# A change to a kernel

A Trainium2 kernel in Tile. Each change is traced through the code before it is run; then its result is given, and at the end why.

## The inputs

From the reference program:

~~~python
D_MODEL = 1024
BATCH = 1
SEQ = 256
DEPTH = 2
HEAD_DIM = 64
ROPE_THETA = 10000.0
NORM_EPS = 1e-6
D_FF = 4 * D_MODEL
Q_BLOCK = 128
A_HEADS = D_MODEL // (2 * HEAD_DIM)
IDX_HEADS = 4
DSA_TOPK = 256
B_HEADS = D_MODEL // (2 * HEAD_DIM)
B_KV_GROUPS = 2
CMP_BLOCK = 32
CMP_STRIDE = 16
CMP_HIDDEN = 256
SLC_BLOCK = 64
SLC_TOPN = 16
WINDOW = 512
C_HEADS = D_MODEL // (2 * HEAD_DIM)
EVEN_SPLITS = (A_HEADS * HEAD_DIM, HEAD_DIM, HEAD_DIM, IDX_HEADS * HEAD_DIM, HEAD_DIM, IDX_HEADS, B_HEADS * HEAD_DIM, 6 * B_KV_GROUPS * HEAD_DIM, 3 * B_HEADS)
EVEN_IN = sum(EVEN_SPLITS)
EVEN_MIX = (A_HEADS + B_HEADS) * HEAD_DIM
ODD_MIX = C_HEADS * 2 * HEAD_DIM
ODD_IN = 3 * ODD_MIX
N_MIXERS = 2
N_POOL_LAYERS = (DEPTH + 1) // 2
N_MOBA_LAYERS = DEPTH // 2
POOL_WINDOWS = (2, 4, 8, 16)
N_POOL_GROUPS = len(POOL_WINDOWS)
POOL_GROUP = D_MODEL // N_POOL_GROUPS
N_HEADS = D_MODEL // HEAD_DIM
MOBA_BLOCK = 256
MOBA_TOPK = 3
Q_CHUNK = 128
NUM_BUCKETS = 32
EPS = 1e-6
def setup_inputs(seed=0):
    out = dict(first_inputs(seed))
    for name, value in second_inputs(seed + 1).items():
        if name != "x":
            out[name + "_2"] = value
    return out
def setup_inputs(seed=0):
    import zlib
    import numpy as np
    out = dict(_drawn_inputs(seed))
    spreads = {}
    factors = {'even_cmp_pe': 8.0,
     'odd_lambda': 8.0,
     'norm_mix_2': 8.0,
     'norm_mlp_2': 4.654,
     'pool_scale_2': 4.25,
     'norm_final_2': 7.892,
     'rel_bias_2': 4.937}
    for name, (base, spread) in spreads.items():
        noise = np.random.default_rng([zlib.crc32(name.encode()), seed]).standard_normal(out[name].shape)
        drawn = base * np.exp(spread * noise) if base else spread * noise
        out[name] = jnp.asarray(drawn.astype(out[name].dtype))
    for name, factor in factors.items():
        out[name] = (out[name] * factor).astype(out[name].dtype)
    return out
~~~

## The kernel

This version passes the check below. Parts that the changes do not touch are left out, as marked.

~~~python
import math
from collections import deque
from contextlib import ExitStack
import concourse.bass as bass
import concourse.tile as tile
from concourse import mybir
from concourse._compat import with_exitstack
F32 = mybir.dt.float32
F32R = mybir.dt.float32r
BF16 = mybir.dt.bfloat16
I32 = mybir.dt.int32
AF = mybir.ActivationFunctionType
ALU = mybir.AluOpType
AX = mybir.AxisListType
D = 1024
T = 256
NK = 8
EPS = 1e-6
NEG = -1e30
LAMBDA_INIT = 0.8 - 0.6 * math.exp(-0.3)
C0_W = 476
K_ID, K_C, K_S, K_CM, K_M2, K_DG, K_BM = 0, 128, 256, 384, 414, 798, 926
K_END = 934
V_MIX0, V_MIX1, V_MLP0, V_MLP1, V_FIN, V_MIX0B, V_MIX1B, V_MLP0B, V_MLP1B, V_PS, V_FINB = range(11)
PIECE, PIECE_ATT, RAW_RING, WP_RING = 1024, 512, 4, 3
AHEAD = 2
SUMS_AT, ROWS_AT, HID_AT, HOOK_AT = 8, 4, 10, 8
F_TOPK = 2.4
F_NSA, F_DSA = (0.45, 0.45), (0.7, 0.7)
F_DIFF0, F_DIFF1 = (0.7, 0.7), (0.6, 0.6)
F_MOBA0, F_MOBA1 = (0.8, 0.8), (0.6, 0.6)
class Background:
    def __init__(self):
        self.q = []
    def add(self, gen, front=False):
        e = [gen, 0.0]
        self.q.insert(0 if front else len(self.q), e)
        return e
    def elapse(self, us):
        for e in self.q:
            e[1] -= us
    def step(self):
        e = next((e for e in self.q if e[1] <= 0), None)
        if e is None:
            e = min(self.q, key=lambda e: e[1])
            self.elapse(e[1])
        e[1] = 0.0
        try:
            v = next(e[0])
        except StopIteration:
            self.q = [o for o in self.q if o is not e]
            return 0.0
        if v < 0:
            e[1] = -v
            return 0.0
        self.elapse(v)
        e[1] = 0.0
        return v
    def fill(self, us):
        while us > 0 and self.q:
            us -= self.step()
    def finish(self, e=None):
        while self.q if e is None else any(o is e for o in self.q):
            self.step()
@with_exitstack
def two_blocks_kernel(ctx: ExitStack, tc: tile.TileContext, A, out):
    nc = tc.nc
    ctx.enter_context(tc.manual_schedule())
    pool = lambda name, bufs, **k: ctx.enter_context(tc.tile_pool(name=name, bufs=bufs, **k))
    const = pool("const", 1)
    big = pool("big", 1)
    rawp = pool("rawp", RAW_RING)
    wp = pool("wp", WP_RING)
    gp = pool("gp", 2)
    work = pool("work", 15)
    small = pool("small", 4)
    PS = bass.MemoryType.PSUM
    acc_p = pool("acc_p", 4, space=PS)
    mm_p = pool("mm_p", 2, space=PS)
    tp_p = pool("tp_p", 1, space=PS)
    pv_p = pool("pv_p", 1, space=PS)
    dram = pool("dram", 1, space=bass.MemoryType.DRAM)
    V, S, G, PE = nc.vector, nc.scalar, nc.gpsimd, nc.tensor
    bg = Background()
    fill = bg.fill
    def act(o, i, func=AF.Copy, **k):
        S.activation(o, i, func, **k)
    def tt(o, a, b, op, eng=None):
        (eng or V).tensor_tensor(o, a, b, op=op)
    def stt(o, a, s, b, op0, op1, **k):
        V.scalar_tensor_tensor(o, a, s, b, op0=op0, op1=op1, **k)
    def ts(o, a, s0, s1, op0, op1=None):
        if op1 is None:
            V.tensor_scalar(o, a, s0, None, op0=op0)
        else:
            V.tensor_scalar(o, a, s0, s1, op0=op0, op1=op1)
    def w2k(dt=F32, n=512, name="w2k"):
        return work.tile([128, n], dt, tag="w2k", name=name)
    def sm(n, tag, bufs=4):
        return small.tile([128, n], F32, tag=tag, bufs=bufs, name=tag)
    def att(n, name, dt=F32):
        return big.tile([128, n], dt, tag=name, name=name)
    def mm(ps, a, b, start, stop):
        PE.matmul(ps, a, b, start=start, stop=stop, skip_group_check=True)
    def mm3(ps, a, b, first, last):
        mm(ps, a[0], b[0], first, False)
        mm(ps, a[0], b[1], False, False)
        mm(ps, a[1], b[0], False, last)
    x = big.tile([128, NK, T], F32, name="x")
    xh = big.tile([128, NK, T + 2], F32R, name="xh")
    xl = big.tile([128, NK, T + 2], F32R, name="xl")
    vecs = const.tile([128, 11, 8], F32, name="vecs")
    kc = const.tile([128, K_END], F32, name="kc")
# ... lines 114 to 117 left out
    ones = const.tile([128, 128], F32, name="ones")
    ident16 = const.tile([128, 128], BF16, name="ident16")
    diag16 = const.tile([128, 128], BF16, name="diag16")
    pet = const.tile([128, 2, 16], F32, name="pet")
    w2t = const.tile([128, 2, 2, 64], F32, name="w2t")
    subg = const.tile([128, 1], F32, name="subg")
    bmod = const.tile([128, 96], F32, name="bmod")
    ccol = const.tile([128, 8], F32, name="ccol")
    cact = const.tile([128, D], F32, name="cact")
    mod = const.tile([128, 96], F32, name="mod")
    items = []
    def want(key, ap, n=2048):
        items.append((key, ap, n))
    for c, n in ((0, C0_W), (1, 512), (3, 256), (None, 0), (2, 512), (4, 512)):
        if c is None:
# ... lines 133 to 139 left out
    def want_mlp(name, up, down, o):
        for s in range(16 + AHEAD):
            if s < 16:
                want((name, "u", s), up[o + s])
            if s >= AHEAD:
                want((name, "d", s - AHEAD), down[o + s - AHEAD])
# ... lines 146 to 164 left out
    class Weights:
        def __init__(self):
            self.raw, self.hl = {}, {}
            self.cur = -1
            self.i = self.o = 0
            self.lows = deque()
            self.size = PIECE
        def load(self, i):
            if i < len(items):
                _, ap, n = items[i]
                self.raw[i] = rawp.tile([128, 2048], F32, tag="raw", name="raw")
                nc.sync.dma_start(self.raw[i][:, :n], ap)
        def high(self):
# ... lines 178 to 183 left out
            if o == 0:
                self.hl[i] = (wp.tile([128, 2048], F32R, tag="whi", name="whi"),
                              wp.tile([128, 2048], F32R, tag="wlo", name="wlo"))
            act(self.hl[i][0][:, o:e], self.raw[i][:, o:e])
            self.lows.append((i, o, e))
            self.i, self.o = (i + 1, 0) if e == n else (i, e)
        def low(self):
            i, o, e = self.lows.popleft()
            hi, lo = self.hl[i]
            tt(lo[:, o:e], self.raw[i][:, o:e], hi[:, o:e].bitcast(F32), ALU.subtract)
            if e == items[i][2]:
                del self.raw[i]
                self.load(i + RAW_RING)
        def piece(self):
            self.high()
            if len(self.lows) > 1:
                self.low()
        def progress(self, frac):
            t = self.cur + WP_RING - 1
            while self.i < len(items) and (self.i < t or (self.i == t and self.o < frac * items[t][2])):
                self.piece()
            if frac == 1.0:
                while self.lows:
                    self.low()
        def get(self, *key):
            self.cur += 1
            assert items[self.cur][0] == key, (items[self.cur][0], key)
            while self.i <= self.cur:
                self.high()
            while self.lows and self.lows[0][0] <= self.cur:
                self.low()
            self.hl.pop(self.cur - 1, None)
            if self.raw.pop(self.cur - 1, None) is not None:
                self.load(self.cur - 1 + RAW_RING)
            n = items[self.cur][2]
            if key[0] == "w1":
                return self.raw[self.cur]
            return [t[:, :n] for t in self.hl[self.cur]]
    W = Weights()
    class Modulation:
        def __init__(self):
            self.t, self.n = {}, 0
        def load(self, i):
            if i < 96:
                self.t[i] = gp.tile([128, D], F32, tag="graw", name="graw")
                nc.sync.dma_start(self.t[i], A["w_mod"][i])
        def start(self):
            self.load(0)
            self.load(1)
            t = sm(8, "silu", 1)
            act(t, ccol, AF.Exp, scale=-1.0)
            yield -1.0
            ts(t, t, 1.0, None, ALU.add)
            V.reciprocal(t, t)
            tt(t, t, ccol, ALU.mult)
            for h in range(2):
                dg = diag(t[:, 4 * h:4 * h + 4], 4)
                yield -1.5
                rw = as_rows(dg)
                yield 0.9
                act(cact[:, h * 512:(h + 1) * 512], rw)
        def step(self):
            i = self.n
            if i < 96:
                self.n += 1
                raw = self.t.pop(i)
                stt(raw, raw, 1.0, cact, ALU.mult, ALU.mult, accum_out=mod[:, i:i + 1])
                self.load(i + 2)
    M = Modulation()
    def scaled_split(k, g):
        scaled_high(k, g)
        scaled_low(k, g)
    def scaled_high(k, g):
        act(xh[:, k, :T], x[:, k, :], AF.Copy, scale=g)
    def scaled_low(k, g):
        stt(xl[:, k, :T], x[:, k, :], g, xh[:, k, :T].bitcast(F32), ALU.mult, ALU.subtract)
    def rsqrt(ss, n, scale):
        v = sm(8, "rs_v")[:, :n]
        ts(v, ss, scale, EPS, ALU.mult, ALU.add)
        return rsqrt_of(v, n)
    def rsqrt_of(v, n):
        t = sm(8, "rs_t")[:, :n]
        y = sm(8, "rs_y")[:, :n]
        ts(t.bitcast(I32), v.bitcast(I32), 1, None, ALU.logical_shift_right)
        ts(y.bitcast(I32), t.bitcast(I32), -1.0, float(0x5f3759df), ALU.mult, ALU.add)
        ts(v, v, -0.5, None, ALU.mult)
        for _ in range(3):
            tt(t, y, y, ALU.mult)
            tt(t, t, v, ALU.mult)
            stt(y, t, 1.5, y, ALU.add, ALU.mult)
        return y
    def diag(r, n):
        dg = w2k(name="dg")[:, :n * 128]
        tt(dg.rearrange("p (a t) -> p a t", a=n), ident[:, None, :].to_broadcast([128, n, 128]),
           r[:, :, None].to_broadcast([128, n, 128]), ALU.mult)
        return dg
    def ps_tile(p, name):
        return p.tile([128, 512], F32, tag={acc_p: "acc", mm_p: "mm", tp_p: "tp", pv_p: "pv"}[p], name=name)
    def as_rows(dg, p=tp_p):
        n = dg.shape[1]
        ps = ps_tile(p, "rw")
        mm(ps[:, :n], ones, dg, True, True)
        return ps[:, :n]
    def pair(j):
        return x[:, 2 * j:2 * j + 2, :].rearrange("p a t -> p (a t)")
    class Stats:
        def __init__(self, w=None, p=tp_p):
            self.ps, self.w, self.sq, self.p = None, w, {}, p
            self.m = 1 if w is None else w.shape[2]
        def square(self, j):
            self.sq[j] = w2k(name="sq")
            act(self.sq[j], pair(j), AF.Square)
            if j in (1, 2) and self.w is None:
                tt(self.sq[0], self.sq[0], self.sq.pop(j), ALU.add, G)
        def sum(self, j):
            if j not in self.sq:
                return
            sq = self.sq.pop(j)
            if self.ps is None:
                self.ps = ps_tile(self.p, "ss")
            m = self.m
            for i in range(2):
                wk = ones[:, 0:1] if self.w is None else self.w[:, 2 * j + i, :]
                for b in range(2):
                    mm(self.ps[:, b * m:(b + 1) * m], sq[:, i * T + b * 128:i * T + (b + 1) * 128], wk,
                       j == 0 and i == 0 and b == 0, j == 3 and i == 1)
        def sums(self):
            for j in range(4):
                self.sum(j)
        def cols(self):
            return self.ps[:, :2 * self.m]
        def rstd(self, name):
            y = small.tile([128, 2], F32, tag=name, bufs=1, name=name)
            V.tensor_copy(y, rsqrt(self.cols(), 2, 1.0 / D))
            return y
    def run(gen, at=None):
        n = 0
        while True:
            try:
                next(gen)
            except StopIteration as e:
                return e.value
            n += 1
            if at and n in at:
                at[n]()
    def g_tok(key, w):
        ps = [acc_p.tile([128, 512], F32, tag="acc", name="pj") for _ in range(2)]
        for it in range(2):
            hi, lo = (t.rearrange("p (k n) -> p k n", k=4) for t in W.get(*key, it))
            for kk in range(4):
                k = 4 * it + kk
                for b in range(2):
                    sl = slice(b * 128, (b + 1) * 128)
                    mm3(ps[b][:, :w], (xh[:, k, sl], xl[:, k, sl]), (hi[:, kk, :], lo[:, kk, :]),
                        k == 0, k == NK - 1)
                    W.progress((2 * kk + b + 1) / 8)
                    yield 0.65 * w / 512
        return ps
# ... lines 342 to 358 left out
    class Gather:
        def __init__(self, n):
            self.n, self.i = n, 0
            self.ps = None
        def gen(self, key, parts):
            hi, lo = (t.rearrange("p (k m n) -> p k m n", k=2, m=8) for t in W.get(*key))
            if self.ps is None:
                self.ps = [acc_p.tile([128, 512], F32, tag="acc", name="dn") for _ in range(4)]
# ... lines 367 to 375 left out
    def shifted(ps, rb, scale, o):
        t = w2k(name="sc")
        bias = sm(2, "bias")
        for m in range(2):
            sl = slice(m * T, (m + 1) * T)
            tt(t[:, sl], ps[m][:, :T], rb, ALU.mult)
            ts(bias[:, m:m + 1], ps[m][:, T:T + 1], scale or 1.0, None, ALU.mult)
        for m in range(2):
            sl = slice(m * T, (m + 1) * T)
            act(o[:, sl], t[:, sl], AF.Identity if scale else AF.Relu, bias=bias[:, m:m + 1], scale=scale or 1.0)
    def mlp(name, st, shift, hook=lambda s, part: None):
        g = Gather(16)
        parts, R = {}, {}
        W.size = PIECE
        def sums():
            st.sums()
            R["dg"] = diag(rsqrt(st.cols(), 2, 1.0 / D), 2)
        def rows():
            rb = R["rb"] = att(T, "rb")
            V.tensor_copy(rb, as_rows(R["dg"], acc_p))
            hidden(0)
        def hidden(s):
            ps = P.pop(s)
            r = w2k(name="r")
            if shift:
                shifted(ps, R["rb"], None, r)
            else:
                stt(r.rearrange("p (a t) -> p a t", a=2), ps.rearrange("p (a t) -> p a t", a=2), 0.0, b2(R["rb"]),
                    ALU.max, ALU.mult)
            hh = w2k(F32R, name="hh")
            act(hh, r, AF.Square)
            act(r, r, AF.Square)
            parts[s] = (hh, r)
        def lower(s):
            hh, r = parts[s]
            hl = w2k(F32R, name="hl")
            tt(hl, r, hh.bitcast(F32), ALU.subtract)
            parts[s] = [(hh[:, i * T:(i + 1) * T], hl[:, i * T:(i + 1) * T]) for i in range(2)]
        P = {}
# ... lines 415 to 431 left out
        W.size = PIECE_ATT
        return g
    def b2(r):
        return r[:, None, :].to_broadcast([128, 2, T])
    def rope(ps, c0, nh, Ct, St, o):
        v = ps[:, c0:c0 + nh * 64].rearrange("p (h d) -> p h d", d=64)
        t1 = w2k(name="t1")[:, :nh * 64].rearrange("p (h d) -> p h d", d=64)
        t2 = w2k(name="t2")[:, :nh * 64].rearrange("p (h d) -> p h d", d=64)
        tt(t1, v, Ct[:, None, :].to_broadcast([128, nh, 64]), ALU.mult)
        tt(t2[:, :, 0:32], v[:, :, 32:64], St[:, None, 0:32].to_broadcast([128, nh, 32]), ALU.mult)
        tt(t2[:, :, 32:64], v[:, :, 0:32], St[:, None, 32:64].to_broadcast([128, nh, 32]), ALU.mult)
        tt(o.rearrange("p (h d) -> p h d", d=64), t1, t2, ALU.add, G)
    def transposes(srcs, dst):
        for i in range(0, len(srcs), 2):
            n = min(2, len(srcs) - i)
            ps = tp_p.tile([128, 512], F32, tag="tp", name="tps")
            for j in range(n):
                for b in range(2):
                    PE.transpose(ps[:, j * T + b * 128:j * T + (b + 1) * 128], srcs[i + j][b], ident)
            act(dst[:, i * T:(i + n) * T], ps[:, :n * T])
    def scale_p(p, r):
        ts(p[:, 0:256], p[:, 0:256], r[:, 1:2], None, ALU.mult)
        ts(p[:, 256:384], p[:, 256:384], r[:, 0:1], None, ALU.mult)
    class Unit:
        def __init__(self, q, k, biases=None, tb=None, norm=None, fin=None, vec_evac=False):
            self.q, self.k, self.biases, self.tb, self.norm, self.fin = q, k, biases, tb, norm, fin
            self.vec_evac = vec_evac
        def scores(self):
            ps = mm_p.tile([128, 512], F32, tag="mm", name="sc")
            msk = self.biases is not None
            mm(ps[:, 0:256], self.q[:, 128:256], self.k, True, not msk)
            mm(ps[:, 256:384], self.q[:, 0:128], self.k[:, 0:128], False, not msk)
            if msk:
                (b1, c1), b0 = self.biases
                mm(ps[:, c1:256], ident16, b1, False, True)
                mm(ps[:, 256:384], ident16, b0, False, True)
            self.ps = ps
        def top(self):
            ps = self.ps
            nm = self.nm = sm(2, "nm")
            if self.tb is None:
                src = ps
                V.tensor_reduce(nm[:, 1:2], ps[:, 0:256], AX.X, ALU.max, negate=True)
                V.tensor_reduce(nm[:, 0:1], ps[:, 256:384], AX.X, ALU.max, negate=True)
            else:
                src = w2k(name="lg")
# ... lines 478 to 484 left out
        def exp(self):
            src, nm = self.src, self.nm
            self.p = w2k(name="p")
            self.l = sm(2, "l")
            act(self.p[:, 0:256], src[:, 0:256], AF.Exp, bias=nm[:, 1:2], accum_out=self.l[:, 1:2])
            act(self.p[:, 256:384], src[:, 256:384], AF.Exp, bias=nm[:, 0:1], accum_out=self.l[:, 0:1])
        def normalise(self):
            r = sm(2, "r")
            V.reciprocal(r, self.l)
            if self.norm is None:
                scale_p(self.p, r)
            else:
                self.p = self.norm(self.p, r)
        def transpose(self):
            self.tps = None
            if self.p is not None:
                p = self.p
                ps = self.tps = tp_p.tile([128, 512], F32, tag="tp", name="pT")
                PE.transpose(ps[:, 0:128], p[:, 256:384], ident)
                PE.transpose(ps[:, 128:256], p[:, 0:128], ident)
                PE.transpose(ps[:, 256:384], p[:, 128:256], ident)
        def evac(self):
            if self.tps is not None:
                self.pT = w2k(name="pTs")
                if self.vec_evac:
                    V.tensor_copy(self.pT[:, 0:384], self.tps[:, 0:384])
                else:
                    act(self.pT[:, 0:384], self.tps[:, 0:384])
    post = deque()
    def attend(units, f1, f2):
        n = len(units)
        for i in range(n + 3):
            if i < n:
                units[i].scores()
                bg.elapse(0.75)
            fill(f1)
            if 2 <= i < n + 2:
                units[i - 2].transpose()
                bg.elapse(0.35)
            if i < n:
                units[i].top()
            if 2 <= i < n + 2:
                units[i - 2].evac()
            if i < n:
                units[i].exp()
            if 1 <= i <= n:
                units[i - 1].normalise()
            if post:
                post.popleft()()
            if i >= 3 and units[i - 3].fin:
                units[i - 3].fin(units[i - 3])
                bg.elapse(0.7)
            fill(f2)
        while post:
            post.popleft()()
            fill(f1 + f2)
    def pv_pair(ps, pTs, vs, first, last):
        for i in range(2):
            mm(ps[64 * i:64 * i + 64, 0:T], vs[i][0], pTs[i][:, 0:256], first, False)
        for i in range(2):
            mm(ps[64 * i:64 * i + 64, 128:256], vs[i][1], pTs[i][:, 256:384], False, last)
    def o_split(ps, oh, ol):
        act(oh, ps)
        tt(ol, ps, oh.bitcast(F32), ALU.subtract)
        return oh, ol
    def o_tiles():
        return [big.tile([128, 4, T], F32R, tag=t, name=t) for t in ("opA", "opB")]
    half_rows = [slice(64 * g, 64 * g + 64) for g in range(2)]
    causal = ((diag16, 128), diag16)
    dup = lambda t, c: t[:, None, c:c + 64].to_broadcast([128, 2, 64])
    def tok_tabs(r):
        tabs = small.tile([128, 4, 2, 64], F32, tag="tabs", bufs=1, name="tabs")
        for b in range(2):
            for i, (t, f) in enumerate(((ropeC, 1.0), (ropeS, 1.0), (ropeC, 0.125), (ropeS, 0.125))):
                ts(tabs[:, i, b, :], t[:, b, :], r[:, b:b + 1], f, ALU.mult, ALU.mult)
        return tabs
    def rope8(ps, tabs, t0):
        ro = []
        for b in range(2):
            o = w2k(name="ro")
            rope(ps[b], 0, 8, tabs[:, t0, b, :], tabs[:, t0 + 1, b, :], o)
            ro.append(o)
        return lambda n0, n1: [[ro[b][:, 128 * i:128 * i + 128] for b in range(2)] for i in range(n0, n1)]
    G.memset(ones, 1.0)
# ... lines 569 to 571 left out
    W.raw[0] = rawp.tile([128, 2048], F32, tag="raw", name="raw")
# ... lines 573 to 586 left out
    W.size = C0_W
# ... lines 588 to 593 left out
    W.size = PIECE
# ... lines 595 to 597 left out
    opA, opB = o_tiles()
    l0 = att(1152, "z")
    ka, ki, ks, kw = (l0[:, 256 * i:256 * i + 256] for i in range(4))
    va = l0[:, 1024:1152].rearrange("p (b d) -> p b d", b=2)
    wi = small.tile([128, 2, 4], F32, tag="wi", bufs=1, name="wi")
    gate = small.tile([128, 2, 24], F32, tag="gate", bufs=1, name="gate")
    gv = gate.rearrange("p b (h c) -> p b h c", c=3)
    qi = att(512, "dq1")
    qb = att(1024, "dq0")
    qa = att(1024, "dk0")
    vsw = att(512, "dv0").rearrange("p (b d) -> p b d", b=2)
    L = {}
    def g_turned(ps, t0, dst, flag):
        t = rope8(ps, L["tabs"], t0)
        yield -5.0
        for i in range(2):
            transposes(t(2 * i, 2 * i + 2), dst[i])
            yield 0.44
        L[flag] = True
    halves_of = lambda t: (t[:, 0:512], t[:, 512:1024])
    def g_main():
        ps = yield from g_tok(("c", 1), 512)
        bg.add(g_turned(ps, 0, (qi, l0[:, 512:1024]), "qi"), True)
        ps = yield from g_tok(("c", 3), 256)
        for b in range(2):
            act(vsw[:, b, :], ps[b][:, 0:256], AF.Copy, scale=L["rt"][:, b:b + 1])
        while not L.get("X"):
            yield -0.3
        hps = acc_p.tile([128, 512], F32, tag="acc", name="hps")
        for c in range(2):
            X = L["X"][c]
            for it in range(2):
                w1 = W.get("w1", c, it)
                for kk in range(8):
                    k = 8 * it + kk
                    sl = slice(kk * 256, (kk + 1) * 256)
                    xs = slice(k * 30, k * 30 + 30)
                    mm(hps[0:30, c * 256:(c + 1) * 256], X[:, xs], w1[:, sl], c == 0 and k == 0, k == 15)
                    W.progress((kk + 1) / 8)
                    yield 0.24
        L["cmp"] = bg.add(g_cmp(hps), True)
        ps = yield from g_tok(("c", 2), 512)
        bg.add(g_turned(ps, 2, halves_of(qb), "qb"), True)
        ps = yield from g_tok(("c", 4), 512)
        bg.add(g_turned(ps, 2, halves_of(qa), "qa"), True)
    def g_prep():
        yield -2.5
        kik = work.tile([128, 512], F32, tag="w2k", name="kik")
        for b in range(2):
            for i in range(2):
                act(kik[:, (2 * i + b) * 128:(2 * i + b + 1) * 128].rearrange("p (a d) -> p a d", a=2),
                    dup(L["kcr"][b], 128 + 64 * i))
        dds = []
        for c, src in ((0, L["kcr"]), (1, L["vct"])):
            dd = work.tile([128, 512], F32, tag="w2k", name="dd")
            dds.append(dd)
            for b in range(2):
                for g in range(2):
                    act(dd[:, (2 * b + g) * 128:(2 * b + g + 1) * 128].rearrange("p (a d) -> p a d", a=2),
                        dup(src[b], 64 * g))
        yield -1.0
        transposes([[kik[:, 256:384], kik[:, 384:512]], [kik[:, 0:128], kik[:, 128:256]]], l0[:, 0:512])
        yield 0.44
        L["ki"] = True
        Xs = []
        for c in range(2):
            dd = dds[c]
            ps = tp_p.tile([128, 512], F32, tag="tp", name="cps")
            for g in range(2):
                for b in range(2):
                    PE.transpose(ps[:, g * T + b * 128:g * T + (b + 1) * 128],
                                 dd[:, (2 * b + g) * 128:(2 * b + g + 1) * 128], ident)
            X = work.tile([128, 16, 2, 15], F32, tag="w2k", name="X")
            for par in range(2):
                rows = half_rows[par]
                for g in range(2):
                    base = ps[rows, g * T + par:g * T + par + 1]
                    src_ap = bass.AP(tensor=base.tensor, offset=base.offset, ap=[base.ap[0], [2, 16], [16, 15]])
                    tt(X[rows, :, g, :], src_ap, pet[rows, c, :, None].to_broadcast([64, 16, 15]), ALU.add)
            Xs.append(X.rearrange("p k g n -> p (k g n)"))
            yield 0.44
        L["X"] = Xs
    def g_cmp(hps):
        hsb = w2k(name="hsb")
        act(hsb[0:30, :], hps[0:30, :])
        yield -1.0
        htp = tp_p.tile([128, 512], F32, tag="tp", name="htp")
# ... lines 685 to 703 left out
        cps = tp_p.tile([128, 512], F32, tag="tp", name="cps2")
        for g in range(2):
            for f in range(2):
                mm(cps[half_rows[g], 0:15], w2t[:, 0, f, :], hx[:, 32 * f + 15 * g:32 * f + 15 * g + 15],
                   f == 0, f == 1)
        kct = small.tile([128, 16], F32, tag="kct", bufs=1, name="kct")
        V.tensor_copy(kct[:, 0:15], cps[:, 0:15])
        vps = tp_p.tile([128, 512], F32, tag="tp", name="vps")
        for f in range(2):
            mm(vps[0:120, 0:64], hrep[:, f].rearrange("p g j n -> p (g j n)"), w2t[:, 1, f, :], f == 0, f == 1)
        vcz = L["vcz"] = work.tile([128, 8, 64], F32, tag="w2k", name="vcz")
        tt(vcz[0:120], vps[0:120, None, 0:64].to_broadcast([120, 8, 64]),
           kc[0:120, K_BM:K_BM + 8, None].to_broadcast([120, 8, 64]), ALU.mult)
        while not L.get("qb"):
# ... lines 718 to 720 left out
        for g in range(2):
            rows = half_rows[g]
            ps = mm_p.tile([128, 512], F32, tag="mm", name="scc")
            for b in range(2):
                for j in range(4):
                    o = (b * 4 + j) * 15
                    mm(ps[:, o:o + 15], qb[rows, j * T + b * 128:j * T + (b + 1) * 128], kct[rows, 0:15],
                       b == 0 and j == 0, True)
            tt(pc[:, 0:240].rearrange("p (b g h n) -> p b g h n", b=2, g=2, h=4)[:, :, g],
               ps[:, 0:120].rearrange("p (b h n) -> p b h n", b=2, h=4),
# ... lines 731 to 746 left out
        ps = tp_p.tile([128, 512], F32, tag="tp", name="pcT")
        for b in range(2):
            PE.transpose(ps[0:120, b * 128:(b + 1) * 128], pc[:, b * 120:(b + 1) * 120], ident)
        pct = L["pct"] = w2k(name="pct")
        V.tensor_copy(pct[0:120, 0:256], ps[0:120, 0:256])
    bg.add(g_main())
    fill(0.6)
# ... lines 754 to 758 left out
    for b in range(2):
        ps = proj0[b]
        r = rt[:, b:b + 1]
        Ck, Sk = tabs[:, 0, b, :], tabs[:, 1, b, :]
        o = w2k(name="kr")
        L["kcr"].append(o)
        rope(ps, 0, 2, Ck, Sk, o[:, 0:128])
        rope(ps, 256, 1, Ck, Sk, o[:, 128:192])
        rope(ps, 348, 1, Ck, Sk, o[:, 192:256])
        vc = w2k(name="vc")[:, 0:128]
        act(vc, ps[:, 128:256], AF.Copy, scale=r)
        L["vct"].append(vc)
        act(va[:, b, :], ps[:, 412:476], AF.Copy, scale=r)
        ts(wi[:, b, :], ps[:, 320:324], r, None, ALU.mult)
# ... lines 773 to 776 left out
    W.size = PIECE_ATT
    bg.add(g_prep(), True)
    bias16 = small.tile([128, 384], BF16, tag="bias16", bufs=1, name="bias16")
    dsa_bias = ((bias16[:, 0:256], 0), bias16[:, 256:384])
    def g_top():
        sc = work.tile([128, 512], F32, tag="w2k", name="score")
        m2 = kc[:, K_M2:K_M2 + 384]
        halves = (slice(0, 256), slice(256, 384))
        while not L.get("qi") or not L.get("ki"):
            yield -0.3
        for h in range(4):
            rows = half_rows[h % 2]
            q = qi[rows, (h // 2) * T:(h // 2 + 1) * T]
            ps = mm_p.tile([128, 512], F32, tag="mm", name="sci")
            mm(ps[:, 0:256], q[:, 128:256], ki[rows, :], True, True)
            mm(ps[:, 256:384], q[:, 0:128], ki[rows, 0:128], False, True)
            rl = w2k(name="rl")
            act(rl[:, 0:384], ps[:, 0:384], AF.Relu)
            yield 0.65
            yield -1.0
            for b, sl in ((1, halves[0]), (0, halves[1])):
                if h == 0:
                    ts(sc[:, sl], rl[:, sl], wi[:, b, 0:1], None, ALU.mult)
                else:
                    stt(sc[:, sl], rl[:, sl], wi[:, b, h:h + 1], sc[:, sl], ALU.mult, ALU.add)
        dgm = kc[:, K_DG:K_DG + 128]
        tt(sc[:, 128:256], sc[:, 128:256], dgm, ALU.add)
        tt(sc[:, 256:384], sc[:, 256:384], dgm, ALU.add)
        selw = work.tile([128, 512], F32, tag="w2k", name="selw")
        src = sc
        for it in range(8):
            m8 = [sm(8, "m8") for _ in halves]
            for i, sl in enumerate(halves):
                V.max(m8[i], src[:, sl])
            for i, sl in enumerate(halves):
                V.match_replace(selw[:, sl], m8[i], src[:, sl], -3e38)
            src = selw
            yield -F_TOPK
        for sl in halves:
            tt(selw[:, sl], selw[:, sl], sc[:, sl], ALU.not_equal)
            stt(bias16[:, sl], selw[:, sl], 1e30, m2[:, sl], ALU.mult, ALU.add)
    bg.add(g_top(), True)
    while not L.get("qb"):
        bg.step()
    ga = Gather(4)
    parts = []
    def nsa_units():
        us = []
        O = {}
        for c in range(4):
            for i, kk in ((1, ks), (2, kw)):
                for g in range(2):
                    def norm(p, r, c=c, g=g, i=i):
                        tt(r, r, gv[:, :, c + 4 * g, i], ALU.mult)
                        scale_p(p, r)
                        return p
                    def fin(u, c=c, i=i):
                        if i == 1:
                            O[c] = pv_p.tile([128, 512], F32, tag="pv", name="o")
                        ps = O[c]
                        o = (i - 1) * 128
                        pv_pair(ps, [u.peer.pT, u.pT],
                                [[vsw[:, b, o + 64 * g:o + 64 * g + 64] for b in range(2)] for g in range(2)],
                                i == 1, False)
                        if i == 2:
                            bg.finish(L["cmp"])
                            for g in range(2):
                                mm(ps[half_rows[g], 0:T], L["vcz"][0:120, c + 4 * g, :], L["pct"][0:120, 0:T],
                                   False, True)
                            parts.append(o_split(ps[:, :T], opA[:, c, :], opB[:, c, :]))
                    u = Unit(qb[half_rows[g], c * T:(c + 1) * T], kk[half_rows[g], :], causal, norm=norm,
                             fin=fin if g else None, vec_evac=g == 0)
                    if g:
                        u.peer = us[-1]
                    us.append(u)
        return us
    def dsa_units():
        us = []
        for c in range(4):
            for g in range(2):
                def fin(u, c=c):
                    ps = pv_p.tile([128, 512], F32, tag="pv", name="o")
                    pv_pair(ps, [u.peer.pT, u.pT], [[va[:, b, :] for b in range(2)]] * 2, True, True)
                    parts.append(o_split(ps[:, :T], xh[:, c, :T], xl[:, c, :T]))
                    if c % 2:
                        i = 2 + c // 2
                        bg.add(ga.gen(("out0", i), parts[2 * i:2 * i + 2]))
                u = Unit(qa[half_rows[g], c * T:(c + 1) * T], ka[half_rows[g], :], dsa_bias,
                         fin=fin if g else None, vec_evac=g == 0)
                if g:
                    u.peer = us[-1]
                us.append(u)
        return us
    bg.add(M.start())
    attend(nsa_units(), *F_NSA)
    bg.finish()
    for i in range(2):
# ... lines 874 to 876 left out
    def res_plain(ga, g, st):
        for j in range(5):
            if j < 4:
                tt(pair(j), ga.ps[j], pair(j), ALU.add)
                for k in (2 * j, 2 * j + 1):
                    scaled_high(k, g[:, k:k + 1])
                st.square(j)
            if j:
                for k in (2 * j - 2, 2 * j - 1):
                    scaled_low(k, g[:, k:k + 1])
        return st
    def mod_step(s, part):
        if s > 2 and (part < 2 or s % 2):
            M.step()
# ... lines 891 to 893 left out
    G.dma_start(lamt, bass.AP(tensor=A["lam"].tensor, offset=A["lam"].offset, ap=[[0, 128], [64, 4], [1, 64]]))
    opA, opB = o_tiles()
    dT = {(h, n): att(1024, f"d{n}{h}") for h in range(2) for n in "qkv"}
    L = {}
    def g_d(half, j):
        ps = yield from g_tok(("d", half, j), 512)
# ... lines 900 to 915 left out
    TB = att(4096, "z").rearrange("p (h j) -> p h j", h=16)
    def t5_bias():
        ps = tp_p.tile([128, 512], F32, tag="tp", name="t5")
        mm(ps[0:16, 0:384], rbt, oht[0], True, True)
        tv = w2k(name="tv")
        tt(tv[0:16, 0:384], ps[0:16, 0:384], oht[1][0:16, :], ALU.add)
        tdr = dram.tile([16, 128, 384], F32, name="tdr")
        G.dma_start(tdr, tv[0:16, None, 0:384].to_broadcast([16, 128, 384]))
        G.dma_start(TB, bass.AP(tensor=tdr.tensor, offset=tdr.offset + 127,
                                ap=[[383, 128], [128 * 384, 16], [1, 256]]))
# ... lines 926 to 945 left out
    def diff_units(half):
        us = []
        vd = dT[half, "v"].rearrange("p (b d) -> p b d", b=2)
        B = {}
        def subln(hp):
            osb, sq = B[hp]
            def d1():
                ps = pv_p.tile([128, 512], F32, tag="pv", name="oss")
                for i in range(4):
                    mm(ps[:, i:i + 1], sq[:, i * 128:(i + 1) * 128], ones[:, 0:1], i == 0, True)
                B["dg", hp] = diag(rsqrt(ps[:, 0:4], 4, 1.0 / 128), 4)
            def d2():
                stt(osb, osb, gsub, as_rows(B["dg", hp]), ALU.mult, ALU.mult)
                oh, ol = (t[:, 2 * hp:2 * hp + 2, :T] for t in ((opA, opB) if half == 0 else (xh, xl)))
                o3 = osb.rearrange("p (a t) -> p a t", a=2)
                act(oh, o3)
                tt(ol, o3, oh.bitcast(F32), ALU.subtract)
                oparts.append([(oh[:, i, :], ol[:, i, :]) for i in range(2)])
                if half:
                    bg.add(ga.gen(("out1", 2 + hp), oparts[-1]))
            post.extend((d1, d2))
        for h in range(4):
            for c in range(2):
                def norm0(p, r, key=h):
                    B["p", key] = p, r
                    return None
                def norm1(p, r, key=h):
                    p0, r0 = B.pop(("p", key))
                    nl = sm(2, "nl")
                    ts(nl, r, nlam, None, ALU.mult)
                    scale_p(p, nl)
                    for sl, i in ((slice(0, 256), 1), (slice(256, 384), 0)):
                        stt(p0[:, sl], p0[:, sl], r0[:, i:i + 1], p[:, sl], ALU.mult, ALU.add)
                    return p0
                def fin(u, h=h):
                    hp, hh = divmod(h, 2)
                    if hh == 0:
                        B[hp] = w2k(name="osb"), w2k(name="sqo")
                    osb, sq = B[hp]
                    ps = pv_p.tile([128, 512], F32, tag="pv", name="o")
                    mm(ps[:, 0:T], vd[:, 0, h * 128:(h + 1) * 128], u.pT[:, 0:256], True, False)
                    mm(ps[:, 128:256], vd[:, 1, h * 128:(h + 1) * 128], u.pT[:, 256:384], False, True)
                    act(osb[:, hh * T:(hh + 1) * T], ps[:, 0:T])
                    act(sq[:, hh * T:(hh + 1) * T], ps[:, 0:T], AF.Square)
                    if hh:
                        subln(hp)
                rows = half_rows[c]
                us.append(Unit(dT[half, "q"][rows, h * T:(h + 1) * T], dT[half, "k"][rows, h * T:(h + 1) * T], causal,
                               norm=norm1 if c else norm0, fin=fin if c else None))
        return us
    post.append(t5_bias)
    attend(diff_units(0), *F_DIFF0)
    for t in rest:
# ... lines 999 to 1003 left out
    fw = small.tile([128, 8, 2], F32, tag="fw", bufs=1, name="fw")
    V.tensor_copy(fw[:, :, 0], ones[:, 0:8])
    tt(fw[:, :, 1], vecs[:, V_FIN, :], vecs[:, V_FIN, :], ALU.mult)
    pmt = [att(1024, f"dv{j}")[:, 0:768].rearrange("p (a n) -> p a n", a=2) for j in range(2)]
    for j in range(4):
        G.dma_start(pmt[j // 2][:, j % 2, :], A["pool_m"][j])
    def mods_of(l):
        ml = mod[:, 48 * l:48 * l + 48]
        tt(ml, ml, bmod[:, 48 * l:48 * l + 48], ALU.add)
        m = ml.rearrange("p (s k) -> p s k", k=8)
        a1, a2 = sm(8, f"a1_{l}", 1), sm(8, f"a2_{l}", 1)
        stt(a1, m[:, 1, :], 1.0, vecs[:, V_MIX0B + l, :], ALU.add, ALU.mult)
        stt(a2, m[:, 4, :], 1.0, vecs[:, V_MLP0B + l, :], ALU.add, ALU.mult)
        return a1, m[:, 0, :], m[:, 2, :], a2, m[:, 3, :], m[:, 5, :]
    MM = {}
    ga1, gps = sm(8, "ga1", 1), sm(8, "gps", 1)
    srh, srl = (t.rearrange("p a t -> p (a t)").rearrange("p (k n) -> p k n", k=8) for t in o_tiles())
    def mods0(s, part):
        mod_step(s, part)
        if s == 14 and part == 1:
            MM[0] = mods_of(0)
            a1, sh1, g1 = MM[0][:3]
            tt(ga1, a1, vecs[:, V_FIN, :], ALU.mult)
            tt(gps, g1, vecs[:, V_PS, :], ALU.mult)
            act(srh, sh1[:, :, None].to_broadcast([128, 8, 128]))
            tt(srl, sh1[:, :, None].to_broadcast([128, 8, 128]), srh.bitcast(F32), ALU.subtract)
    def mods1(s, part):
        mod_step(s, part)
        if s == 15 and part == 2:
            MM[1] = mods_of(1)
    g = mlp("mlp1", res_plain(ga, vecs[:, V_MLP1, :], Stats(p=acc_p)), False, mods0)
    def shift_cols(sh):
        sh2 = sh[:, :, None].to_broadcast([128, 8, 2])
        act(xh[:, :, T:], sh2)
        tt(xl[:, :, T:], sh2, xh[:, :, T:].bitcast(F32), ALU.subtract)
# ... lines 1039 to 1054 left out
    hi, lo = (t.rearrange("p (g k n) -> p g k n", g=4, k=2) for t in W.get("pool"))
    z = [att(1024, f"d{n}0") for n in "qk"]
    zps = []
    for gg in range(2):
        zp = [ps_tile(p, "zp") for p in ((mm_p, mm_p), (tp_p, pv_p))[gg]]
        zps.append(zp)
        for e in range(2):
            g_ = 2 * gg + e
# ... lines 1063 to 1069 left out
    for gg in range(2):
        ps = ps_tile(acc_p, "zs")
# ... lines 1072 to 1078 left out
        act(t, ps)
        zsh.append(t)
        stf.sum(2 * gg)
        stf.sum(2 * gg + 1)
# ... lines 1083 to 1088 left out
    for gg in range(2):
        for b in range(2):
            stt(z[b][:, gg * 512:(gg + 1) * 512], zps[gg][b], r4[:, 2 + b:3 + b], zsh[gg], ALU.mult, ALU.add)
        if gg == 0:
            dg = diag(r4[:, 0:2], 2)
    yps = [ps_tile(acc_p, "yp") for _ in range(4)]
    for j in range(4):
        for i in range(2):
            o = (2 * j + i) * 128
            pm = pmt[j // 2][:, j % 2, :]
            mm(yps[j][:, i * T:(i + 1) * T], z[0][:, o:o + 128], pm[:, 0:256], i == 0, False)
            mm(yps[j][:, i * T + 128:(i + 1) * T], z[1][:, o:o + 128], pm[:, 256:384], False, True)
        if j == 0:
# ... lines 1102 to 1110 left out
    R = {}
    def sums():
        st.sums()
        R["dg"] = diag(rsqrt(st.cols(), 2, 1.0 / D), 2)
    def rows():
        R["rb"] = att(T, "rb")
        V.tensor_copy(R["rb"], as_rows(R["dg"], acc_p))
    def normed_in_place(k, r):
        t = w2k(name="mn")[:, :T]
        stt(t, x[:, k, :], a1[:, k:k + 1], r, ALU.mult, ALU.mult)
        act(xh[:, k, :T], t, AF.Identity, bias=sh1[:, k:k + 1])
        stt(xl[:, k, :T], t, sh1[:, k:k + 1], xh[:, k, :T].bitcast(F32), ALU.add, ALU.subtract)
    pools = ((mm_p, mm_p), (tp_p, pv_p), (acc_p, acc_p), (acc_p, acc_p))
    P = []
# ... lines 1125 to 1135 left out
    def g_m(half):
        for w in range(2 if half else 0):
            for i in range(2):
                ps = yield from g_ch("qk", half, w, i)
                act(dT[half, "qk"[w]][:, i * 512:(i + 1) * 512], ps, AF.Copy, scale=1.0 if w else 0.125)
        ps = yield from g_tok(("v", half), 512)
        for b in range(2):
            act(dT[half, "v"][:, b * 512:(b + 1) * 512], ps[b])
# ... lines 1144 to 1147 left out
    def moba_units(half):
# ... lines 1149 to 1151 left out
        for c in range(4):
            for g in range(2):
                def fin(u, c=c):
                    ps = pv_p.tile([128, 512], F32, tag="pv", name="o")
                    pv_pair(ps, [u.peer.pT, u.pT],
                            [[vd[:, b, (2 * c + g) * 64:(2 * c + g + 1) * 64] for b in range(2)] for g in range(2)],
                            True, True)
                    parts.append(o_split(ps[:, :T], oh[:, c, :T], ol[:, c, :T]))
                    if half and c % 2:
                        i = 2 + c // 2
                        bg.add(ga.gen(("o2", i), parts[2 * i:2 * i + 2]))
# ... lines 1163 to 1181 left out
    rw = as_rows(diag(rsqrt(st.cols(), 2, 1.0 / D), 2))
# ... lines 1183 to 1186 left out
def _consts():
# ... lines 1188 to 1194 left out
    C = np.concatenate([cos, cos], 1).reshape(2, 128, 64).transpose(1, 0, 2)
# ... lines 1196 to 1224 left out
def _arrays(i):
    import numpy as np
    c = np.ascontiguousarray
    def vec(a):
        return a.reshape(8, 128).T
    def up(w):
        return w.reshape(8, 128, -1, 2, 128).transpose(2, 1, 0, 3, 4).reshape(-1, 128, 2048)
    def rows(w):
        return w.reshape(-1, 2, 128, 1024).transpose(0, 2, 1, 3).reshape(-1, 128, 2048)
    def tok(w):
        n = w.shape[1]
        return w.reshape(2, 4, 128, n).transpose(0, 2, 1, 3).reshape(2, 128, 4 * n)
    k, t5, pm = _consts()
    A = {"consts": k, "t5": t5, "pool_m": pm}
# ... lines 1239 to 1245 left out
    qa, ka, va, qi, ki, wi, qb, kvb, gb = (w[:, o[j]:o[j + 1]] for j in range(9))
# ... lines 1247 to 1280 left out
def kernel(**inputs):
# ... lines 1282 to 1287 left out
    for n, a in arrays.items():
        feed[f"in_{n}_dram"] = a
        A[n] = nc.dram_tensor(f"in_{n}_dram", a.shape, mybir.dt.from_np(a.dtype), kind="ExternalInput").ap()
    out = nc.dram_tensor("out_0_dram", (128, NK, T), F32, kind="ExternalOutput").ap()
# ... lines 1292 to 1297 left out
~~~

## The check

Each version is built for the chip and then run in the instruction-level simulator with its race detector on. The run must end, and the outputs must be finite and agree with the reference within bounds. A version can fail by a data race, a semaphore race, a deadlock, NaN or inf, wrong values, a read of memory that it has not written, or a refusal by the build. The simulator fills memory that was never written with NaN and refuses most reads of bytes that still belong to an earlier tile. Tile gives a tile its slot at its first write; tiles of one tag take their slots in the order in which the code first writes them, while other ready work may be reordered; a deadlock over slots is found when the kernel is built. The race detector takes semaphore waits and drains, with what follows from them, as order. Queue order serves between TensorE's matmuls and transposes, except in the row-tile case below; on another engine it does not order a compute instruction's write after an earlier compute instruction's read, whatever the distance. It also counts as data races, when nothing orders them, two engines on one PSUM bank and 32-partition quadrant, reads included; two matmuls from different row tiles of one tiling mode into one bank and quadrant; and two Pool instructions in which different Q7 cores both read or both write the same 16 partitions, the cores being counted from each operand's start partition. A wait on an engine's compute instruction covers its earlier compute instructions. Most reads of SBUF or PSUM bytes last written under another tensor's name are refused, padding included.

## Change 1, to the kernel above

~~~diff
--- before.py
+++ after.py
@@ -25,6 +25,7 @@
 PIECE, PIECE_ATT, RAW_RING, WP_RING = 1024, 512, 4, 3
 AHEAD = 2
 SUMS_AT, ROWS_AT, HID_AT, HOOK_AT = 8, 4, 10, 8
+PREP0, PREP1 = 4.0, 3.0
 F_TOPK = 2.4
 F_NSA, F_DSA = (0.45, 0.45), (0.7, 0.7)
 F_DIFF0, F_DIFF1 = (0.7, 0.7), (0.6, 0.6)
@@ -169,6 +170,7 @@
             self.i = self.o = 0
             self.lows = deque()
             self.size = PIECE
+            self.lag = 0.0
         def load(self, i):
             if i < len(items):
                 _, ap, n = items[i]
@@ -200,9 +202,10 @@
                 self.low()
         def progress(self, frac):
             t = self.cur + WP_RING - 1
+            frac -= self.lag
             while self.i < len(items) and (self.i < t or (self.i == t and self.o < frac * items[t][2])):
                 self.piece()
-            if frac == 1.0:
+            if frac == 1.0 - self.lag:
                 while self.lows:
                     self.low()
         def get(self, *key):
@@ -433,14 +436,14 @@
         return g
     def b2(r):
         return r[:, None, :].to_broadcast([128, 2, T])
-    def rope(ps, c0, nh, Ct, St, o):
+    def rope(ps, c0, nh, Ct, St, o, eng=G):
         v = ps[:, c0:c0 + nh * 64].rearrange("p (h d) -> p h d", d=64)
         t1 = w2k(name="t1")[:, :nh * 64].rearrange("p (h d) -> p h d", d=64)
         t2 = w2k(name="t2")[:, :nh * 64].rearrange("p (h d) -> p h d", d=64)
         tt(t1, v, Ct[:, None, :].to_broadcast([128, nh, 64]), ALU.mult)
         tt(t2[:, :, 0:32], v[:, :, 32:64], St[:, None, 0:32].to_broadcast([128, nh, 32]), ALU.mult)
         tt(t2[:, :, 32:64], v[:, :, 0:32], St[:, None, 32:64].to_broadcast([128, nh, 32]), ALU.mult)
-        tt(o.rearrange("p (h d) -> p h d", d=64), t1, t2, ALU.add, G)
+        tt(o.rearrange("p (h d) -> p h d", d=64), t1, t2, ALU.add, eng)
     def transposes(srcs, dst):
         for i in range(0, len(srcs), 2):
             n = min(2, len(srcs) - i)
@@ -635,13 +638,16 @@
                     mm(hps[0:30, c * 256:(c + 1) * 256], X[:, xs], w1[:, sl], c == 0 and k == 0, k == 15)
                     W.progress((kk + 1) / 8)
                     yield 0.24
+                if it < c:
+                    bg.add(M.start(), True)
+                    W.lag = 0.5
         L["cmp"] = bg.add(g_cmp(hps), True)
         ps = yield from g_tok(("c", 2), 512)
         bg.add(g_turned(ps, 2, halves_of(qb), "qb"), True)
         ps = yield from g_tok(("c", 4), 512)
         bg.add(g_turned(ps, 2, halves_of(qa), "qa"), True)
     def g_prep():
-        yield -2.5
+        yield -PREP0
         kik = work.tile([128, 512], F32, tag="w2k", name="kik")
         for b in range(2):
             for i in range(2):
@@ -655,7 +661,7 @@
                 for g in range(2):
                     act(dd[:, (2 * b + g) * 128:(2 * b + g + 1) * 128].rearrange("p (a d) -> p a d", a=2),
                         dup(src[b], 64 * g))
-        yield -1.0
+        yield -PREP1
         transposes([[kik[:, 256:384], kik[:, 384:512]], [kik[:, 0:128], kik[:, 128:256]]], l0[:, 0:512])
         yield 0.44
         L["ki"] = True
@@ -762,9 +768,9 @@
         Ck, Sk = tabs[:, 0, b, :], tabs[:, 1, b, :]
         o = w2k(name="kr")
         L["kcr"].append(o)
-        rope(ps, 0, 2, Ck, Sk, o[:, 0:128])
-        rope(ps, 256, 1, Ck, Sk, o[:, 128:192])
-        rope(ps, 348, 1, Ck, Sk, o[:, 192:256])
+        rope(ps, 0, 2, Ck, Sk, o[:, 0:128], V)
+        rope(ps, 256, 1, Ck, Sk, o[:, 128:192], V)
+        rope(ps, 348, 1, Ck, Sk, o[:, 192:256], V)
         vc = w2k(name="vc")[:, 0:128]
         act(vc, ps[:, 128:256], AF.Copy, scale=r)
         L["vct"].append(vc)
@@ -818,6 +824,7 @@
     bg.add(g_top(), True)
     while not L.get("qb"):
         bg.step()
+    W.lag = 0.0
     ga = Gather(4)
     parts = []
     def nsa_units():
@@ -867,7 +874,6 @@
                     u.peer = us[-1]
                 us.append(u)
         return us
-    bg.add(M.start())
     attend(nsa_units(), *F_NSA)
     bg.finish()
     for i in range(2):
~~~

### Trace

1. The diff, in order.
 - New constants `PREP0, PREP1 = 4.0, 3.0`, used only as waits in the host-side ordering.
 - `Weights.lag` is subtracted in `progress`. It touches the order of `whi`/`wlo` pieces.
 - `rope` gains `eng=G`; its final add may run on another engine. Tag w2k.
 - `g_main` adds `bg.add(M.start(), True)` and `W.lag = 0.5` when `it < c`. Tags graw, silu, w2k and tp (one PSUM slot), and the constant `cact`.
 - `g_prep` waits become 4.0 and 3.0.
 - The three `rope` calls for `kr` pass V.
 - `W.lag = 0.0` after the `qb` loop.
 - The old `bg.add(M.start())` before `attend(nsa_units(), ...)` is removed.

2. Lag arithmetic: can the flush test miss? At the last trip frac is 1.0; with lag 0.5 it becomes 0.5, compared with `1.0 - self.lag` = 0.5, both exact. With lag 0.0 nothing changes. A middle trip, frac 0.625, becomes 0.125, so fewer pieces are made ahead. Unfinished pieces are caught by `while self.i <= self.cur: self.high()` and the low loop in `get`. The raw tile of an item is dropped only in `low` at its end or by `get` once `cur` is beyond it, after its lows are done. No operand is read unwritten here.

3. Rope on V: the inputs t1 and t2 are SBUF w2k tiles at partition 0, the output a w2k slice. `tensor_tensor` with two SBUF inputs in the same quadrant is legal on VectorE. Semaphores come from Tile, and the readers (`act` in `g_prep`) still follow the writes in code. Closed.

4. How often is `M.start()` added? c=0: it=0 and it=1 give false. c=1: it=0 gives 0<1, true; it=1 false. Once. Its reads are `ccol`, `ident` and `ones`, constants whose writers are outside this generator; the old position came later, but `ident` and `ones` are already used by `g_prep`. The `ccol` load is in lines left out. `load(0)` and `load(1)` take the two graw slots; nothing else uses them before `M.step`. `cact` is written in two 512-wide halves before `M.step` reads it.

5. The tp tag has one slot (`tp_p = pool("tp_p", 1, ...)`). Which generators hold it across a yield? `transposes`, `g_prep` and the visible tail of `g_cmp` write and read it without a yield. `M.start` does not: `rw = as_rows(dg)`, `yield 0.9`, then `act(cact[...], rw)`. Question: can another generator write a tp tile inside that yield?

6. Order by hand. `step` takes the first queue entry with `e[1] <= 0`. Take time 0 when `g_main` adds M at the front.
 - `g_main` itself goes on to it=1, kk=0: 0.24.
 - M's first step runs at 0.24; `yield -1.0` makes it ready at 1.24.
 - `g_main` kk=1 to kk=5 reach 1.44. M's second step (diag) runs there; `yield -1.5` makes it ready at 2.94.
 - kk=6 and kk=7 reach 1.92. Then `L["cmp"] = bg.add(g_cmp(hps), True)` puts g_cmp ahead of M, and `g_tok(("c", 2), 512)` yields 0.65: 2.57.
 - g_cmp runs `act(hsb[0:30, :], ...)`, `yield -1.0`, ready at 3.57.
 - `g_main` reaches 3.22. M is ready: `as_rows` writes tp tile `rw`, `yield 0.9`, time 4.12.
 - Next step: g_cmp is first in the queue and ready (3.57 < 4.12). It creates `htp` in tag tp and goes on before M's `act(cact, rw)`.

7. Does `g_top` shift this? Counting from the first fill: 16 yields of 0.65 plus three of 0.44 end the first projection near 11.7; `g_turned` sets qi near 18.0; the four `sci` heads then run at about 18.0, 19.9, 21.7 and 23.6. M is added near 26.2, when `g_top` is already in its top-k loop, which yields only `-F_TOPK` and no positive time. So step 6 stands, subject to fills in the lines left out (754 to 758), which could move the heads by a step.

8. What does that order mean for the slot? The first write of `htp` by TensorE needs `rw` released, and the release follows ScalarE's `act(cact[:, 0:512], rw)`. That activation is traced after g_cmp's instructions up to its next yield. If any ScalarE instruction among those depends on `htp`, the queue gives a cycle: ScalarE waits for the transpose, the transpose waits for the slot, the slot waits for a later ScalarE instruction. Under `tc.manual_schedule()` ScalarE's instructions should keep their traced order, so the later activation cannot overtake. The lines that read `htp` (685 to 703) are left out, so whether ScalarE is the reader, or a yield falls first, is not visible. They turn `hsb` into `hx` and `hrep`, and an activation there is plausible.

9. Was this closed before? Formerly M was appended at the back, behind g_cmp and `g_main`. It was added only after the `qb` loop, when g_cmp had its early tp tiles behind it, so these were not met by a held `rw` in this way. `attend` also takes tp tiles between fills, so a held `rw` could meet `pT` there; a vector evacuation of `pT` leaves ScalarE free to reach the later activation. Holding the slot is therefore not always fatal, which keeps some doubt. If ready work may pass a blocked tile, ScalarE's `act(cact, rw)` would come through too; `ctx.enter_context(tc.manual_schedule())` suggests that the traced order is kept.

10. Remaining places. w2k has 15 slots: around then X (2), score, selw, hsb, dg and the two `ro` tiles are live, with short ones beside them, below 15 as far as the lines show. The longer prep waits move `g_prep` later, but `g_main` polls `L["X"]` and `g_top` polls `ki`, so no order is lost. Tag silu has one slot and one use.

11. Weighing: values and races look untouched, because Tile orders by tile accesses. The one new danger is the single tp slot held by `rw` while g_cmp, placed in front, asks for it. The hand run reaches that order on the printed yields; only the reader in the left-out lines and the scheduler's freedom remain open. The forecast is a slot deadlock, found at build.

Verdict before the run: it deadlocks (chance of passing: 36 in 100).

### Result

The version deadlocked.

~~~text
DeadlockException: Deadlock detected!
Tile htp_657 (needed by I-658, InstMatmult from kernel.py::692) is waiting for a slot of tag 'tp' of pool 'tp_p' (bufs=1); all of that tag's slots are held by rw_655.
Tile raw_691 (needed by I-692, InstDMACopy from kernel.py::178) is waiting for a slot of tag 'raw' (without tag= or offset=, a tile's tag is its name) of pool 'rawp' (bufs=4); all of that tag's slots are held by raw_585, raw_605, raw_607, raw_642.
If the tiles on a line above must be live at the same time, raise bufs= for their tag or give some of them another tag.
  line 1298, in kernel: with tile.TileContext(nc) as tc:
~~~

## Trying a fix

Steps 6 and 8 found this: rw_655 holds the only tp slot when htp_657 (I-658) asks for it. The raw_691 wait likely follows from the stall. M.start must read its rows before yielding, and use acc, so that a tp tile held in g_cmp's left-out lines cannot block it.

~~~diff
--- before.py
+++ after.py
@@ -243,7 +243,7 @@
                 dg = diag(t[:, 4 * h:4 * h + 4], 4)
                 yield -1.5
-                rw = as_rows(dg)
+                rw = as_rows(dg, acc_p)
+                act(cact[:, h * 512:(h + 1) * 512], rw)
                 yield 0.9
-                act(cact[:, h * 512:(h + 1) * 512], rw)
         def step(self):
             i = self.n
~~~

The rows tile is now written and read with no yield between, outside tag tp, so M.start can no longer hold the slot htp needs. In acc, hps and the two tiles of the c 2 projection make at most three, leaving the fourth for rw. Later g_turned stands in front and reads its projection tiles first. What remains is the raw wait, if it has a cause of its own, and w2k pressure from the left-out part of g_cmp. Chance of passing: 84 in 100.

The patched version passed the check.

The run bears out that `rw`'s hold on the only tp slot was the fault, and the `raw` wait went with it; the patched version was not run on a chip. The patch cures the fault for the check. "and use acc" is not shown to be needed: it guesses at left-out lines. Given up is the chance for other work to be queued between the rows' matmul and its activation.

## Why change 1 failed

A one-slot tag is free again only after its tile's last reader, so that reader must not be queued behind work that waits for the tag's next tile. Here `rw`'s activation was issued after `g_cmp` had asked for `htp`, and it was never reached; that a ScalarE instruction which needs `htp` stood in front of it is inferred, since the reader of `htp` is in the left-out lines. In the passing kernel the same lines stood in `M.start()`, but it was added only once `L["qb"]` was set. `g_cmp` polls that flag after writing its early tp tiles, and the first fills after the add came in `attend`.

On a chip. The build stops while the instructions are being ordered, so no program exists and nothing reaches a chip.

The trace in hindsight. The forecast was right, by the true cause. Steps 5, 6 and 8 decided it, and the times of step 6 recount. Steps 7 and 8 rested in part on left-out lines (the fills, and the reader of `htp`). Step 4 is wrong in one detail: `g_prep` uses `ident` but not `ones`. Its conclusion stands, because `G.memset(ones, 1.0)` comes earlier in the code and Tile orders the read after it. The result settles that nothing let the later activation through; the exact reader stays unseen. Step 10's sum of w2k slots was partial, and neither the message nor the patched version's run shows a shortage of that tag. The raw tag was not foreseen as a second waiter.

To carry over. When a generator is moved to a new place in a cooperative queue, check every tile of a one-slot tag that it keeps across a `yield`: if another generator can ask for the tag in between, the tile's last reader must not stand behind work that waits for the new tile. Issuing that reader before the `yield` is the simple way to make sure.
